# A change to a kernel

A Trainium2 kernel in Tile for eight cores. Each change is traced through the code before it is run; then its result is given, and at the end why.

## The inputs

From the reference program:

~~~python
D_MODEL = 1024
BATCH = 1
SEQ = 1024
DEPTH = 1
CHUNK = 64
RNN_WIDTH = 1024
RNN_HEADS = 8
RNN_HEAD_DIM = RNN_WIDTH // RNN_HEADS
CONV_WIDTH = 4
LRU_C = 8.0
SGU_WIDTH = 1024
SGU_GROUPS = 8
SGU_GROUP_DIM = SGU_WIDTH // SGU_GROUPS
SGU_BLOCK = 2 * CHUNK
D_FF = 3 * D_MODEL
FFN_CONV_WIDTH = 3
N_BRANCHES = 2
N_MOD = 6
EPS = 1e-6
IN_COLS = 2 * RNN_WIDTH + 2 * SGU_WIDTH + N_BRANCHES * D_MODEL
kernel_name = "hybrid_rglru_sgu_convffn_block"
_drawn_inputs = setup_float32
def setup_float32(seed: int = 0) -> dict:
    key = jax.random.key(0)
    ks = jax.random.split(key, 26)
    def nrm(k, shape, scale):
        return jax.random.normal(k, shape, jnp.float32) * scale
    a_c = jax.random.uniform(ks[12], (DEPTH, RNN_WIDTH), jnp.float32, 0.9, 0.999)
    s = a_c ** (1.0 / LRU_C)
    lru_lambda = jnp.log(s) - jnp.log1p(-s)
    return {
        "x": nrm(ks[0], (BATCH, SEQ, D_MODEL), 1.0),
        "c": nrm(ks[1], (BATCH, D_MODEL), 1.0),
        "w_ada": nrm(ks[2], (DEPTH, D_MODEL, N_MOD * D_MODEL), D_MODEL ** -0.5),
        "b_ada": nrm(ks[3], (DEPTH, N_MOD * D_MODEL), 0.02),
        "norm_mix_g": 1.0 + nrm(ks[4], (DEPTH, D_MODEL), 0.05),
        "w_in": nrm(ks[5], (DEPTH, D_MODEL, IN_COLS), D_MODEL ** -0.5),
        "rnn_conv_w": nrm(ks[6], (DEPTH, CONV_WIDTH, RNN_WIDTH), CONV_WIDTH ** -0.5),
        "rnn_conv_b": nrm(ks[7], (DEPTH, RNN_WIDTH), 0.02),
        "lru_w_a": nrm(ks[8], (DEPTH, RNN_HEADS, RNN_HEAD_DIM, RNN_HEAD_DIM), RNN_HEAD_DIM ** -0.5),
        "lru_b_a": nrm(ks[9], (DEPTH, RNN_WIDTH), 0.02),
        "lru_w_x": nrm(ks[10], (DEPTH, RNN_HEADS, RNN_HEAD_DIM, RNN_HEAD_DIM), RNN_HEAD_DIM ** -0.5),
        "lru_b_x": nrm(ks[11], (DEPTH, RNN_WIDTH), 0.02),
        "lru_lambda": lru_lambda,
        "sgu_ln_g": 1.0 + nrm(ks[13], (DEPTH, SGU_WIDTH), 0.05),
        "sgu_ln_b": nrm(ks[14], (DEPTH, SGU_WIDTH), 0.02),
        "sgu_w_s": nrm(ks[15], (DEPTH, SGU_GROUPS, SGU_BLOCK, SGU_BLOCK), SGU_BLOCK ** -0.5),
        "sgu_b_s": 1.0 + nrm(ks[16], (DEPTH, SGU_GROUPS, SGU_BLOCK), 0.1),
        "w_branch_a": nrm(ks[17], (DEPTH, RNN_WIDTH, D_MODEL), RNN_WIDTH ** -0.5),
        "w_branch_b": nrm(ks[18], (DEPTH, SGU_WIDTH, D_MODEL), SGU_WIDTH ** -0.5),
        "w_out": nrm(ks[19], (DEPTH, D_MODEL, D_MODEL), D_MODEL ** -0.5),
        "norm_ffn_g": 1.0 + nrm(ks[20], (DEPTH, D_MODEL), 0.05),
        "w_up": nrm(ks[21], (DEPTH, D_MODEL, 2 * D_FF), D_MODEL ** -0.5),
        "ffn_conv_w": nrm(ks[22], (DEPTH, FFN_CONV_WIDTH, 2 * D_FF), FFN_CONV_WIDTH ** -0.5),
        "ffn_conv_b": nrm(ks[23], (DEPTH, 2 * D_FF), 0.02),
        "w_down": nrm(ks[24], (DEPTH, D_FF, D_MODEL), D_FF ** -0.5),
        "norm_final_g": 1.0 + nrm(ks[25], (D_MODEL,), 0.05),
    }
def setup_float32(seed=0):
    import zlib
    import numpy as np
    out = dict(_drawn_inputs(seed))
    spreads = {}
    factors = {'lru_b_a': 38.301,
     'lru_b_x': 8.0,
     'sgu_ln_g': 6.996,
     'sgu_ln_b': 28.588,
     'ffn_conv_b': 6.072,
     'rnn_conv_b': 3.577,
     'sgu_b_s': 3.564,
     'norm_ffn_g': 2.725}
    for name, (base, spread) in spreads.items():
        noise = np.random.default_rng([zlib.crc32(name.encode()), seed]).standard_normal(out[name].shape)
        drawn = base * np.exp(spread * noise) if base else spread * noise
        out[name] = __import__('jax').numpy.asarray(drawn.astype(out[name].dtype))
    for name, factor in factors.items():
        out[name] = (out[name] * factor).astype(out[name].dtype)
    return out
def setup_inputs():
    return {k: jnp.asarray(v).astype(jnp.bfloat16) for k, v in setup_float32(0).items()}
~~~

## The kernel

This version passes the check below.

~~~python
from concourse import mybir, bass, masks
from concourse.libnrt import PhysicalAddress, get_dma_mask_from_physical, logical_to_physical_core_id
BF = mybir.dt.bfloat16
F32 = mybir.dt.float32
AF = mybir.ActivationFunctionType
OP = mybir.AluOpType
SH = ("core_a", "core_b", "hbm")
EPS = 1e-6
def input_shard_spec():
    return {
        "rnn_conv_w": (None, None, SH),
        "rnn_conv_b": (None, SH),
        "lru_w_a": (None, SH, None, None),
        "lru_b_a": (None, SH),
        "lru_w_x": (None, SH, None, None),
        "lru_b_x": (None, SH),
        "lru_lambda": (None, SH),
        "sgu_ln_g": (None, SH),
        "sgu_ln_b": (None, SH),
        "sgu_w_s": (None, SH, None, None),
        "sgu_b_s": (None, SH, None),
    }
def kernel(tc, ins, outs):
    nc = tc.nc
    V, S, G, T = nc.vector, nc.scalar, nc.gpsimd, nc.tensor
    out = outs[0]
    def bc(ap, shape):
        return ap.to_broadcast(shape)
    def dep(later, earlier, reason):
        tc.add_manual_dep(
            later.ins, earlier.ins.name,
            mybir.DependencyInfo(mybir.DependencyClass.Sync, mybir.DependencyReason.DATA), reason=reason)
    with tc.sbuf_pool(name="sb", bufs=1) as pool, tc.psum_pool(name="ps", bufs=1) as pp, \
            tc.manual_schedule():
        def tl(shape, dt=BF, name=None, tag=None, bufs=None):
            kw = {}
            if tag is not None:
                kw["tag"] = tag
            if bufs is not None:
                kw["bufs"] = bufs
            return pool.tile(shape, dt, name=name, **kw)
        cnt = [0]
        def ps(tag="mm", shape=(128, 512), bufs=None, dt=F32):
            bufs = {"mm": 5, "bb": 2, "sm": 1}[tag]
            cnt[0] += 1
            return pp.tile(list(shape), dt, name=f"p{cnt[0]}_{tag}", tag=tag, bufs=bufs)
        e0r = tl([128, 8, 2], F32, "e0r")
        e1r = tl([128, 8, 4], F32, "e1r")
        str_ = [tl([128, 8, 24], F32, f"str{w}") for w in range(2)]
        yar = [tl([128, 8, 64], BF, f"yar{w}") for w in range(2)]
        ubr = [tl([128, 8, 64], BF, f"ubr{w}") for w in range(2)]
        tgr = [tl([128, 8, 2, 64], BF, f"tgr{w}") for w in range(2)]
        H2 = [tl([128, 8, 8, 64], BF, f"H2{w}") for w in range(2)]
        acr = [[tl([128, 8, 64], BF, f"acr{w}{j}") for j in range(3)] for w in range(2)]
        shared = [e0r, e1r, *str_, *yar, *ubr, *tgr, *H2, *acr[0], *acr[1]]
        with tc.collective(replica_groups=[list(range(8))], shared_outs=[s[:] for s in shared], sems=28) as cc:
            si = [0]
            def xch(dst, src, a2a):
                sem = cc.sems[si[0]]
                si[0] += 1
                if a2a:
                    pat = dict(rearrange="R p S f -> S p R f")
                else:
                    pat = dict(repeat="R p f -> S p R f")
                inc = cc.remote_dma_broadcast_einops(dst, src, remote_sem=sem, **pat)
                cc.wait_inc(sem, inc, acquire=[dst])
                return cc.last_trigger
            inflight = []
            def load(dst, src, nbytes, lim=1100000):
                d_ = nc.sync.dma_start(out=dst, in_=src)
                tot = nbytes
                for e, nb in reversed(inflight):
                    tot += nb
                    if tot > lim:
                        dep(d_, e, "bounded load depth")
                        break
                inflight.append((d_, nbytes))
                return d_
            X = ins["x"][0]
            wada = ins["w_ada"][0].rearrange("(k p) c -> p k c", p=128)
            bada = ins["b_ada"][0].rearrange("(a p) -> a p", p=128)
            win = ins["w_in"][0].rearrange("(k p) c -> p k c", p=128)
            rowsL = tl([9, 128], BF, "rowsL")
            rowsE = tl([10, 128], BF, "rowsE")
            rowsA = tl([7, 128], BF, "rowsA")
            rowsB = tl([2, 128], BF, "rowsB")
            rowsC = tl([20, 128], BF, "rowsC")
            fcr = tl([4, 2, 384], BF, "fcr")
            lwa = tl([128, 128], BF, "lwa")
            lwx = tl([128, 128], BF, "lwx")
            ws = tl([128, 128], BF, "ws")
            bsr = tl([1, 128], BF, "bsr")
            fcw = ins["ffn_conv_w"][0].rearrange("t (s c) -> t s c", s=2)
            fcb = ins["ffn_conv_b"][:, :].rearrange("t (s c) -> t s c", s=2)
            xo = tl([128, 1024], BF, "xo")
            xo_src = X.rearrange("(w t) d -> w t d", w=2)
            S.dma_start(out=rowsL[0:8, :], in_=ins["c"][0].rearrange("(a p) -> a p", p=128))
            S.dma_start(out=rowsL[8:9, :], in_=ins["lru_lambda"][:, :])
            pid = nc.sync.partition_id()
            for w in range(2):
                load(xo[w * 64:(w + 1) * 64, :], xo_src[w, bass.ds(pid * 64, 64), :], 131072)
            ada1 = tl([128, 8, 256], BF, "ada1", tag="ada", bufs=2)
            for hh in range(2):
                load(ada1[:, 4 * hh:4 * hh + 4, :], wada[:, 4 * hh:4 * hh + 4, bass.ds(pid * 256, 256)], 262144,
                     lim=2000000)
            nc.sync.dma_start(out=rowsE[0:8, :], in_=ins["norm_mix_g"][0].rearrange("(a p) -> a p", p=128))
            nc.sync.dma_start(out=rowsE[8:10, :], in_=bada[bass.ds(pid * 2, 2), :])
            w_sec = {}
            winT = tl([128, 6144], BF, "winT", tag="win")
            def load_sec(nm, base, width):
                o = {"xr": 0, "zv": 1024, "gr": 2048, "zu": 3072, "g": 4096}[nm]
                w_sec[nm] = winT[:, o:o + 8 * width].rearrange("p (k c) -> p k c", k=8)
                return [load(w_sec[nm][:, 4 * h:4 * h + 4, :], win[:, 4 * h:4 * h + 4, bass.ds(pid * width + base, width)],
                             256000) for h in range(2)]
            load_sec("xr", 0, 128)
            first_w = load_sec("zv", 3072, 128)[1]
            nc.sync.dma_start(out=lwa[:], in_=ins["lru_w_a"][0, 0])
            nc.sync.dma_start(out=lwx[:], in_=ins["lru_w_x"][0, 0])
            nc.sync.dma_start(out=ws[:], in_=ins["sgu_w_s"][0, 0])
            gr_w = load_sec("gr", 1024, 128)[1]
            load_sec("g", 4096, 256)
            second_w = load_sec("zu", 2048, 128)[0]
            nc.sync.dma_start(out=rowsC[0:8, :], in_=ins["norm_ffn_g"][0].rearrange("(a p) -> a p", p=128))
            nc.sync.dma_start(out=rowsC[8:16, :], in_=ins["norm_final_g"][:].rearrange("(a p) -> a p", p=128))
            nc.sync.dma_start(out=rowsC[16:20, :], in_=bada[bass.ds(pid * 4 + 16, 4), :])
            nc.sync.dma_start(out=fcr[0:3], in_=fcw[:, :, bass.ds(pid * 384, 384)])
            nc.sync.dma_start(out=fcr[3:4], in_=fcb[:, :, bass.ds(pid * 384, 384)])
            def load_big(src, nm, tag):
                wt = tl([128, 8, 1024], BF, nm, tag=tag)
                s = src.rearrange("(k p) c -> p k c", p=128)
                for i in range(8):
                    load(wt[:, i, :], s[:, i, :], 262144)
                return wt
            wB = load_big(ins["w_branch_b"][0], "wB", "wb")
            wA = load_big(ins["w_branch_a"][0], "wA", "wa")
            ada2 = []
            for hh in range(2):
                a2 = tl([128, 8, 256], BF, f"ada2{hh}", tag="ada", bufs=2)
                for h in range(2):
                    load(a2[:, 4 * h:4 * h + 4, :],
                         wada[:, 4 * h:4 * h + 4, bass.ds(pid * 512 + 2048 + hh * 256, 256)], 262144)
                ada2.append(a2)
            wO = load_big(ins["w_out"][0], "wO", "wo")
            wup = ins["w_up"][0].rearrange("(k p) (s c) -> p k s c", p=128, s=2)
            wu = tl([128, 8, 2, 384], BF, "wu")
            for kk in range(4):
                for s_ in range(2):
                    load(wu[:, 2 * kk:2 * kk + 2, s_, :], wup[:, 2 * kk:2 * kk + 2, s_, bass.ds(pid * 384, 384)],
                         200000)
            ones = tl([128, 512], BF, "ones")
            V.memset(ones[:], 1.0)
            identf = tl([128, 128], F32, "identf")
            masks.make_identity(nc, identf[:])
            ident = tl([128, 128], BF, "ident")
            V.tensor_copy(ident[:], identf[:])
            tril = tl([128, 128], BF, "tril")
            masks.make_lower_triangular(nc, tril[:])
            mhalf = tl([128, 4], F32, "mhalf")
            V.memset(mhalf[:], -0.5)
            epst = tl([128, 1], F32, "epst")
            V.memset(epst[:], EPS)
            dmy = tl([128, 2], F32, "dmy")
            V.memset(dmy[:], 0.5)
            for i, nm in enumerate(["rnn_conv_b", "lru_b_a", "lru_b_x"]):
                G.dma_start(out=rowsA[4 + i:5 + i, :], in_=ins[nm][:, :])
            G.dma_start(out=rowsA[0:4, :], in_=ins["rnn_conv_w"][0])
            def warm(n):
                p = ps("mm")
                for _ in range(n):
                    T.matmul(p[:], ones[:, 0:128], ones[:], start=True, stop=True)
            S.activation(dmy[:, 1:2], dmy[:, 0:1], AF.Gelu_apprx_tanh)
            warm(4)
            pL = ps("sm", bufs=2, dt=BF, shape=(128, 32))
            T.transpose(pL[:, 0:9], rowsL[:], ident[0:9, 0:9])
            colL = tl([128, 9], F32, "colL")
            V.tensor_copy(colL[:], pL[:, 0:9])
            th = tl([128, 8], F32, "th")
            S.activation(th[:], colL[:, 0:8], AF.Tanh, scale=0.5)
            cact = tl([128, 8], BF, "cact")
            V.scalar_tensor_tensor(cact[:], th[:], 1.0, colL[:, 0:8], OP.add, OP.mult)
            warm(7)
            colE = tl([128, 10], F32, "colE")
            sqj = tl([128, 1024], BF, "sqj", tag="F", bufs=3)
            ssq = tl([128, 2], F32, "ssq")
            V.scalar_tensor_tensor(sqj[:, 0:512], xo[:, 0:512], 1.0 / 1024, xo[:, 0:512], OP.mult, OP.mult,
                                   accum_out=ssq[:, 0:1])
            S.activation(sqj[:, 512:1024], xo[:, 512:1024], AF.Square, scale=1.0 / 32, accum_out=ssq[:, 1:2])
            V.scalar_tensor_tensor(ssq[:, 0:1], ssq[:, 0:1], EPS, ssq[:, 1:2], OP.add, OP.add)
            G.tensor_tensor(ssq[:, 0:1], ssq[:, 0:1], mhalf[:, 0:1], OP.pow)
            dg = tl([128, 128], BF, "dg")
            V.tensor_scalar(dg[:], ident[:], ssq[:, 0:1], None, OP.mult)
            def ada_mm(wt, psum, n, col0):
                for q in range(n):
                    for k in range(8):
                        T.matmul(psum[:, col0 + q:col0 + q + 1], wt[:, k, q * 128:(q + 1) * 128], cact[:, k:k + 1],
                                 start=(k == 0), stop=(k == 7))
            e0s = tl([128, 2], F32, "e0s")
            xn = [tl([128, 8, 64], BF, f"xn{w}", tag="xn", bufs=2) for w in range(2)]
            def own_t(w):
                pn = [ps(t, shape=(128, 256)) for t in ("bb", "mm")]
                for k in range(8):
                    T.matmul(pn[k // 4][:, (k % 4) * 64:(k % 4 + 1) * 64], xo[:, k * 128:(k + 1) * 128],
                             dg[:, w * 64:(w + 1) * 64], start=True, stop=True)
                S.activation(xn[w][:, 0:4, :], pn[0][:].rearrange("p (a b) -> p a b", b=64), AF.Copy)
                return V.tensor_copy(xn[w][:, 4:8, :], pn[1][:].rearrange("p (a b) -> p a b", b=64))
            def own_send(w, after=None, halves=(0, 1)):
                for h in halves:
                    t_ = xch(H2[w][:, :, 4 * h:4 * h + 4, :].rearrange("p r k t -> p r (k t)"),
                             xn[w][:, 4 * h:4 * h + 4, :].rearrange("p k t -> p (k t)"), False)
                    if h == 0 and after is not None:
                        dep(t_, after, "loads first")
            n0_op = own_t(0)
            pm1 = ps("sm", bufs=2, shape=(128, 8))
            ada_mm(ada1, pm1, 2, 0)
            pA = ps("mm", dt=BF, shape=(128, 32))
            T.transpose(pA[:, 0:10], rowsE[:], ident[0:10, 0:10])
            V.tensor_copy(colE[:], pA[:, 0:10])
            V.scalar_tensor_tensor(e0s[:], pm1[:, 0:2], 0.5, colE[:, 8:10], OP.mult, OP.add)
            n1_op = own_t(1)
            own_send(0, halves=(0,))
            xch(e0r[:], e0s[:], False)
            own_send(0, halves=(1,))
            for i, nm in enumerate(["sgu_ln_g", "sgu_ln_b"]):
                G.dma_start(out=rowsB[i:1 + i, :], in_=ins[nm][:, :])
            G.dma_start(out=bsr[:], in_=ins["sgu_b_s"][0])
            dep(first_w, n0_op, "exchange first")
            sp = tl([128, 1], F32, "sp")
            S.activation(dmy[:, 1:2], dmy[:, 0:1], AF.Softplus)
            S.activation(sp[:], colL[:, 8:9], AF.Softplus, scale=-1.0)
            gd = tl([128, 1], F32, "gd")
            S.activation(gd[:], colL[:, 8:9], AF.Gelu_apprx_tanh)
            sp2 = tl([128, 1], F32, "sp2")
            V.tensor_scalar(sp2[:], sp[:], 2.0, None, OP.mult)
            sp4 = tl([128, 1], F32, "sp4")
            V.tensor_scalar(sp4[:], sp[:], -4.0, None, OP.mult)
            warm(12)
            A1 = tl([128, 8], F32, "A1")
            B1 = tl([128, 8], F32, "B1")
            V.scalar_tensor_tensor(A1[:].rearrange("p (a b) -> p a b", b=2), e0r[:, 4:8, :], 1.0,
                                   colE[:, 0:8].rearrange("p (a b) -> p a b", b=2), OP.add, OP.mult)
            V.tensor_copy(B1[:].rearrange("p (a b) -> p a b", b=2), e0r[:, 0:4, :])
            hcar = tl([128, 1], F32, "hcar")
            hTs = {}
            def modulate(w, k, eng):
                h_ = tl([128, 512], BF, f"hT{w}{k}", tag=f"hT{k}", bufs=2)
                src = H2[w][:, :, k, :]
                dst = h_[:].rearrange("p (r t) -> p r t", t=64)
                if eng is S:
                    S.activation(dst, src, AF.Identity, bias=B1[:, k:k + 1], scale=A1[:, k:k + 1])
                else:
                    eng.tensor_scalar(dst, src, A1[:, k:k + 1], B1[:, k:k + 1], OP.mult, OP.add)
                hTs.setdefault(w, {})[k] = h_
            def sec_mm(w, nm, c0=0):
                p = ps("mm")
                for k in range(8):
                    T.matmul(p[:], w_sec[nm][:, k, c0:c0 + 128], hTs[w][k][:], start=(k == 0), stop=(k == 7))
                return p
            st8 = {0: {}, 1: {}}
            hx = tl([128, 3], F32, "hx")
            hh = tl([128, 3], F32, "hh")
            def rnn_halo():
                V.tensor_scalar(hh[:], hx[:], cw[0], None, OP.mult)
                V.scalar_tensor_tensor(hh[:, 0:2], hx[:, 1:3], cw[1], hh[:, 0:2], OP.mult, OP.add)
                V.scalar_tensor_tensor(hh[:, 0:1], hx[:, 2:3], cw[2], hh[:, 0:1], OP.mult, OP.add)
            def rnn_mm(w):
                p = sec_mm(w, "xr")
                c1 = tl([128, 512], BF, f"c1{w}", tag="c1")
                S.activation(c1[:], p[:], AF.Identity, bias=cb, scale=cw[3])
                st8[w]["px"], st8[w]["c1"] = p, c1
            def rnn_cv(w):
                p, c1 = st8[w]["px"], st8[w]["c1"]
                xc = tl([128, 512], BF, f"xc{w}", tag="xc")
                if w == 1:
                    V.tensor_tensor(c1[:, 0:3], c1[:, 0:3], hh[:], OP.add)
                V.scalar_tensor_tensor(c1[:, 1:512], p[:, 0:511], cw[2], c1[:, 1:512], OP.mult, OP.add)
                V.scalar_tensor_tensor(c1[:, 2:512], p[:, 0:510], cw[1], c1[:, 2:512], OP.mult, OP.add)
                V.scalar_tensor_tensor(xc[:, 3:512], p[:, 0:509], cw[0], c1[:, 3:512], OP.mult, OP.add)
                V.tensor_copy(xc[:, 0:3], c1[:, 0:3])
                if w == 0:
                    V.tensor_copy(hx[:], p[:, 509:512])
                st8[w]["xc"] = xc
            def zv_mm(w):
                p = ps("mm")
                hT = hTs[w]
                for t in range(4):
                    for k in range(8):
                        T.matmul(p[:, t * 128:(t + 1) * 128], hT[k][:, t * 128:(t + 1) * 128], w_sec["zv"][:, k, :],
                                 start=(k == 0), stop=(k == 7))
                v = tl([128, 4, 128], BF, f"v{w}", tag="v", bufs=2)
                S.activation(v[:].rearrange("p a b -> p (a b)"), p[:], AF.Gelu_apprx_tanh)
                st8[w]["v"] = v
            def zv_stats(w):
                v = st8[w]["v"]
                st = tl([128, 24], F32, f"st{w}", tag="st", bufs=2)
                for t in range(4):
                    V.bn_stats(st[:, t * 6:(t + 1) * 6], v[:, t, :])
                xch(str_[w][:], st[:], False)
            def rnn_b(w):
                d = st8[w]
                xc = d["xc"]
                pr = ps("mm")
                T.matmul(pr[:], lwa[:], xc[:], start=True, stop=True)
                pi = ps("mm")
                T.matmul(pi[:], lwx[:], xc[:], start=True, stop=True)
                tr = tl([128, 512], F32, f"tr{w}", tag="tr")
                ti = tl([128, 512], BF, f"ti{w}", tag="ti")
                t_ = tl([128, 512], F32, f"t{w}", tag="t_")
                S.activation(tr[:], pr[:], AF.Tanh, bias=hba[:, 0:1], scale=0.5)
                S.activation(ti[:], pi[:], AF.Tanh, bias=hba[:, 1:2], scale=0.5)
                S.activation(t_[:], tr[:], AF.Tanh, bias=sp2[:], scale=sp2[:])
                V.scalar_tensor_tensor(ti[:], ti[:], 1.0, xc[:], OP.add, OP.mult)
                d.update(tr=tr, ti=ti, t_=t_)
            def rnn_exp(w):
                tr = st8[w]["tr"]
                S.activation(tr[:], tr[:], AF.Exp, bias=sp4[:], scale=sp4[:])
            def rnn_act(w):
                d = st8[w]
                tr, t_ = d["tr"], d["t_"]
                S.activation(t_[:], t_[:], AF.Sqrt, scale=0.25)
            def rnn_c1(w):
                d = st8[w]
                V.scalar_tensor_tensor(d["t_"][:], d["tr"][:], 1.0, d["t_"][:], OP.add, OP.mult)
                V.tensor_tensor(d["t_"][:], d["t_"][:], d["ti"][:], OP.mult)
            def rnn_c2(w):
                d = st8[w]
                h = tl([128, 512], F32, f"h{w}", tag="h")
                init = 0.0 if w == 0 else hcar[:]
                V.tensor_tensor_scan(h[:], d["tr"][:], d["t_"][:], init, OP.mult, OP.add)
                d["h"] = h
            def rnn_c3(w):
                d = st8[w]
                h = d["h"]
                yg = tl([128, 8, 64], BF, f"yg{w}", tag="yg", bufs=1)
                (G, V)[w].tensor_tensor(yg[:].rearrange("p a b -> p (a b)"), h[:], d["gr"][:], OP.mult)
                xch(yar[w][:], yg[:], True)
                if w == 0:
                    V.tensor_copy(hcar[:], h[:, 511:512])
            def sec(w, nm, c0=0, key=None):
                st8[w]["p" + (key or nm)] = sec_mm(w, nm, c0)
            def gelu_of(w, nm):
                g = tl([128, 512], BF, f"{nm}_{w}", tag=f"gl{nm}", bufs=2)
                S.activation(g[:], st8[w]["p" + nm][:], AF.Gelu_apprx_tanh)
                st8[w][nm] = g
            def gate_mm(w, b):
                sec(w, "g", b * 128, f"g{b}")
            def gate_act(w, b):
                if b == 0:
                    st8[w]["tg"] = tl([128, 8, 2, 64], BF, f"tg{w}", tag="tg", bufs=1)
                tg = st8[w]["tg"]
                p = st8[w][f"pg{b}"]
                S.activation(tg[:, :, b, :], p[:].rearrange("p (s f) -> p s f", f=64), AF.Tanh, scale=0.5)
                if b == 1:
                    xch(tgr[w][:].rearrange("p s b f -> p s (b f)"), tg[:].rearrange("p s b f -> p s (b f)"), True)
            def sgu_norm1(w):
                mv = tl([128, 4, 2], F32, f"mv{w}", tag="mv")
                rs = tl([128, 4], F32, f"rs{w}", tag="rs")
                for t in range(4):
                    V.bn_aggr(mv[:, t, :], str_[w][:, :, t * 6:(t + 1) * 6])
                V.tensor_scalar(rs[:], mv[:, :, 1], EPS, None, OP.add)
                G.tensor_tensor(rs[:], rs[:], mhalf[:], OP.pow)
                st8[w]["mv"], st8[w]["rs"] = mv, rs
            def sgu_norm2(w):
                v, mv, rs = st8[w]["v"], st8[w]["mv"], st8[w]["rs"]
                for t in range(4):
                    G.tensor_scalar(v[:, t, :], v[:, t, :], mv[:, t, 0:1], rs[:, t:t + 1], OP.subtract, OP.mult)
            def mix_mm(w):
                v = st8[w]["v"]
                p = ps("mm")
                for t in range(4):
                    T.matmul(p[:, t * 128:(t + 1) * 128], v[:, t, :], wsT[:], start=True, stop=True)
                st8[w]["pmix"] = p
            def mix_ev(w):
                p = st8[w]["pmix"]
                sg = tl([128, 512], BF, f"sg{w}", tag="sg")
                V.scalar_tensor_tensor(sg[:].rearrange("p (a b) -> p a b", b=128),
                                       p[:].rearrange("p (a b) -> p a b", b=128), lng,
                                       bc(Cb[:, None, :], [128, 4, 128]), OP.mult, OP.add)
                ub = tl([128, 8, 64], BF, f"ub{w}", tag="ub", bufs=1)
                V.tensor_tensor(ub[:].rearrange("p a b -> p (a b)"), sg[:], st8[w]["zu"][:], OP.mult)
                xch(ubr[w][:], ub[:], True)
            for k, e_ in enumerate((V, V, V, G, S, V, V, V)):
                modulate(0, k, e_)
            own_send(1, gr_w)
            pP = ps("sm", dt=BF, shape=(128, 16))
            T.transpose(pP[:, 0:7], rowsA[:], ident[0:7, 0:7])
            colA = tl([128, 10], F32, "colA")
            V.tensor_copy(colA[:, 0:7], pP[:, 0:7])
            cw = [colA[:, i:1 + i] for i in range(4)]
            cb = colA[:, 4:5]
            lng, lnb = colA[:, 8:9], colA[:, 9:10]
            hba = tl([128, 2], F32, "hba")
            V.tensor_scalar(hba[:], colA[:, 5:7], 0.5, None, OP.mult)
            rnn_mm(0)
            rnn_cv(0)
            V.tensor_tensor(ws[:], ws[:], tril[:], OP.mult)
            rnn_halo()
            zv_mm(0)
            zv_stats(0)
            sec(0, "gr")
            gelu_of(0, "gr")
            rnn_b(0)
            rnn_exp(0)
            pW = ps("sm", dt=BF, shape=(128, 136))
            T.transpose(pW[:, 0:128], ws[:], ident[:])
            T.transpose(pW[:, 128:130], rowsB[:], ident[0:2, 0:2])
            wsT = tl([128, 128], BF, "wsT")
            V.tensor_copy(wsT[:], pW[:, 0:128])
            V.tensor_copy(colA[:, 8:10], pW[:, 128:130])
            gate_mm(0, 0)
            pC = ps("sm", bufs=2, shape=(128, 256))
            T.matmul(pC[:, 0:128], ones[:, 0:128], wsT[:], start=True, stop=True)
            T.matmul(pC[:, 128:256], ones[0:1, 0:128], bsr[:], start=True, stop=True)
            Cb = tl([128, 128], F32, "Cb")
            V.tensor_copy(Cb[:], pC[:, 128:256])
            V.scalar_tensor_tensor(Cb[:], pC[:, 0:128], lnb, Cb[:], OP.mult, OP.add)
            for k, e_ in enumerate((G, G, G, G, V, V, V, V)):
                modulate(1, k, e_)
            gate_act(0, 0)
            gate_mm(0, 1)
            sgu_norm1(0)
            gate_act(0, 1)
            sgu_norm2(0)
            rnn_act(0)
            rnn_c1(0)
            sec(0, "zu")
            pD = ps("sm", bufs=2, dt=BF, shape=(128, 64))
            T.transpose(pD[:, 0:20], rowsC[:], ident[0:20, 0:20])
            for i in range(6):
                T.transpose(pD[:, 20 + 4 * i:24 + 4 * i], fcr[:, i // 3, (i % 3) * 128:(i % 3 + 1) * 128],
                            ident[0:4, 0:4])
            colC = tl([128, 44], F32, "colC")
            V.tensor_copy(colC[:], pD[:, 0:44])
            xoT = tl([128, 8, 2, 64], BF, "xoT")
            pX = ps("bb", dt=BF, shape=(128, 1024), bufs=2)
            for k in range(8):
                T.transpose(pX[:, k * 128:(k + 1) * 128], xo[:, k * 128:(k + 1) * 128], ident[:])
            V.tensor_copy(xoT[:].rearrange("p k w t -> p (k w t)"), pX[:])
            gelu_of(0, "zu")
            rnn_mm(1)
            mix_mm(0)
            rnn_c2(0)
            rnn_c3(0)
            mix_ev(0)
            rnn_cv(1)
            zv_mm(1)
            zv_stats(1)
            sec(1, "gr")
            gelu_of(1, "gr")
            rnn_b(1)
            rnn_exp(1)
            rnn_act(1)
            sec(1, "zu")
            gelu_of(1, "zu")
            x2 = [tl([128, 8, 64], F32, f"x2{w}") for w in range(2)]
            r64 = lambda a: a.rearrange("p (a b) -> p a b", b=64)
            f3 = lambda a: a.rearrange("p a b c -> p (a b) c")
            def ws_half(p, wt, rhs, h):
                for m in range(4):
                    for k in range(8):
                        T.matmul(p[:, m * 64:(m + 1) * 64], wt[:, k, (4 * h + m) * 128:(4 * h + m + 1) * 128],
                                 rhs[:, k, :], start=(k == 0), stop=(k == 7))
            mp = {}
            hs = (slice(0, 4), slice(4, 8))
            def branch_mm(w, b, halves=(0, 1)):
                for h in halves:
                    p = ps(("bb", "mm")[h], shape=(128, 256))
                    ws_half(p, (wA, wB)[b], (yar, ubr)[b][w], h)
                    mp[(w, b, h)] = r64(p[:])
            mpart = {}
            def merge(w, b, last):
                tg = f3(tgr[w][:, 4 * b:4 * b + 4])
                m1 = tl([128, 8, 64], F32, f"m{b}{w}", tag="F", bufs=3)
                mpart[(w, b)] = m1
                if last:
                    mp[w] = tl([128, 8, 64], BF, f"mm{w}", tag="m", bufs=2)
                for i, h in enumerate(hs):
                    V.scalar_tensor_tensor(m1[:, h, :], tg[:, h, :], 1.0, mp[(w, b, i)], OP.add, OP.mult)
                    if last:
                        V.tensor_tensor(mp[w][:, h, :], m1[:, h, :], mpart[(w, 1 - b)][:, h, :], OP.add)
            def outproj(w):
                po = [ps(t, shape=(128, 256)) for t in ("bb", "mm")]
                for ph in ((0, 0), (0, 1), (1, 0), (1, 1)):
                    kh, mh = ph
                    for m in range(4):
                        for k in range(4 * kh, 4 * kh + 4):
                            T.matmul(po[mh][:, m * 64:(m + 1) * 64],
                                     wO[:, k, (4 * mh + m) * 128:(4 * mh + m + 1) * 128], mp[w][:, k, :],
                                     start=(m == 0 and k == 0), stop=(k == 7), skip_group_check=True)
                mp[(w, "o")] = po
            def addres(dst, po, gate, res, sq, nm):
                for i, h in enumerate(hs):
                    t1 = tl([128, 4, 64], F32, f"{nm}{i}", tag="H", bufs=2)
                    V.tensor_tensor(t1[:], r64(po[i][:]), bc(gate[:, h, None], [128, 4, 64]), OP.mult)
                    V.tensor_tensor(dst[:, h, :], t1[:], res[:, h, :], OP.add)
                    S.activation(sq[:, h, :], dst[:, h, :], AF.Square)
            def resid(w):
                sq = tl([128, 8, 64], BF, f"sq{w}", tag="sq", bufs=2)
                addres(x2[w], mp[(w, "o")], hg1, xoT[:, :, w, :], sq, f"bt{w}")
                mp[(w, "sq")] = sq
            def ymul(w):
                y = tl([128, 8, 64], F32, f"y{w}", tag="F", bufs=3)
                V.tensor_tensor(y[:], x2[w][:], bc(A2[:, :, None], [128, 8, 64]), OP.mult)
                mp[(w, "y")] = y
            def ssum(w):
                p = ps("sm", bufs=2, shape=(128, 66))
                sq = mp[(w, "sq")]
                for k in range(8):
                    T.matmul(p[0:64, 64:65], sq[:, k, :], ones[:, 0:1], start=(k == 0), stop=(k == 7))
                rv = tl([64, 1], F32, f"rv{w}", tag="rv", bufs=2)
                V.tensor_scalar(rv[:], p[0:64, 64:65], 1.0 / 1024, EPS, OP.mult, OP.add)
                G.tensor_tensor(rv[:], rv[:], mhalf[0:64, 0:1], OP.pow)
                mp[(w, "ss")] = (p, rv)
            def rdiag(w):
                dd = tl([64, 64], BF, f"dd{w}", tag="dd", bufs=2)
                V.tensor_scalar(dd[:], ident[0:64, 0:64], mp[(w, "ss")][1][:], None, OP.mult)
                mp[(w, "dd")] = dd
            def h2_(w):
                p = mp[(w, "ss")][0]
                y = mp[(w, "y")]
                T.matmul(p[:, 0:64], ones[0:64, 0:128], mp[(w, "dd")][:], start=True, stop=True)
                h2 = tl([128, 8, 64], BF, f"h2{w}", tag="h2", bufs=1)
                for h in hs:
                    V.tensor_tensor(y[:, h, :], y[:, h, :], bc(p[:, None, 0:64], [128, 4, 64]), OP.mult)
                    V.tensor_tensor(h2[:, h, :], y[:, h, :], bc(B2[:, h, None], [128, 4, 64]), OP.add)
                    xch(H2[w][:, :, h, :].rearrange("p r k t -> p r (k t)"),
                        h2[:, h, :].rearrange("p k t -> p (k t)"), False)
            branch_mm(0, 1)
            sgu_norm1(1)
            sgu_norm2(1)
            hg1 = tl([128, 8], F32, "hg1")
            A2 = tl([128, 8], F32, "A2")
            B2 = tl([128, 8], F32, "B2")
            g2 = tl([128, 8], F32, "g2")
            r4 = lambda a: a.rearrange("p (a b) -> p a b", b=4)
            branch_mm(0, 0)
            merge(0, 1, False)
            merge(0, 0, True)
            pm2 = ps("sm", bufs=2, shape=(128, 8))
            for hh in range(2):
                ada_mm(ada2[hh], pm2, 2, 2 * hh)
            e1s = tl([128, 4], F32, "e1s")
            V.scalar_tensor_tensor(e1s[:], pm2[:, 0:4], 0.5, colC[:, 16:20], OP.mult, OP.add)
            xch(e1r[:], e1s[:], False)
            gate_mm(1, 0)
            gate_act(1, 0)
            mix_mm(1)
            rnn_c1(1)
            rnn_c2(1)
            mix_ev(1)
            rnn_c3(1)
            gate_mm(1, 1)
            gate_act(1, 1)
            V.tensor_scalar(r4(hg1[:]), e1r[:, 0:2, :], 0.5, None, OP.mult)
            V.tensor_copy(r4(B2[:]), e1r[:, 2:4, :])
            V.scalar_tensor_tensor(r4(A2[:]), e1r[:, 4:6, :], 1.0, r4(colC[:, 0:8]), OP.add, OP.mult)
            V.tensor_copy(r4(g2[:]), e1r[:, 6:8, :])
            outproj(0)
            resid(0)
            branch_mm(1, 1)
            ssum(0)
            ymul(0)
            rdiag(0)
            branch_mm(1, 0, (0,))
            merge(1, 1, False)
            h2_(0)
            branch_mm(1, 0, (1,))
            merge(1, 0, True)
            outproj(1)
            resid(1)
            wD = [None] * 3
            def load_down(j, tag):
                wt = tl([128, 8, 1024], BF, f"wD{j}", tag=tag)
                s = ins["w_down"][0].rearrange("(r j p) c -> j p r c", j=3, p=128)
                for i in range(8):
                    load(wt[:, i, :], s[j, :, i, :], 262144)
                wD[j] = wt
            load_down(0, "wa")
            load_down(1, "wb")
            load_down(2, "wo")
            halo = [None] * 6
            zbs, cvs = {}, {}
            cc4 = lambda i, t: colC[:, 20 + 4 * i + t:21 + 4 * i + t]
            def up_mm(w, j, s_):
                i = s_ * 3 + j
                n = 6 * w + 2 * j + s_
                p = ps("mm")
                for k in range(8):
                    T.matmul(p[:], wu[:, k, s_, j * 128:(j + 1) * 128], H2[w][:, :, k, :],
                             start=(k == 0), stop=(k == 7))
                a = tl([128, 512], BF, f"fa{w}{i}", tag=["c1", "xc", "ti", "fa"][n % 4])
                S.activation(a[:], p[:], AF.Identity, bias=cc4(i, 3), scale=cc4(i, 2))
                zbs[(w, i)] = (p, a)
            def up_cv(w, j, s_):
                i = s_ * 3 + j
                p, a = zbs[(w, i)]
                if w == 1:
                    V.scalar_tensor_tensor(a[:, 0:1], halo[i][:, 1:2], cc4(i, 1), a[:, 0:1], OP.mult, OP.add)
                    V.scalar_tensor_tensor(a[:, 0:2], halo[i][:], cc4(i, 0), a[:, 0:2], OP.mult, OP.add)
                V.scalar_tensor_tensor(a[:, 1:512], p[:, 0:511], cc4(i, 1), a[:, 1:512], OP.mult, OP.add)
                V.scalar_tensor_tensor(a[:, 2:512], p[:, 0:510], cc4(i, 0), a[:, 2:512], OP.mult, OP.add)
                if w == 0:
                    halo[i] = tl([128, 2], F32, f"halo{i}")
                    V.tensor_copy(halo[i][:], p[:, 510:512])
                cvs[(w, i)] = a
            def up_gelu(w, j):
                g = tl([128, 512], BF, f"fg{w}{j}", tag=["sg", "fg"][(3 * w + j) % 2])
                S.activation(g[:], cvs[(w, j)][:], AF.Gelu_apprx_tanh)
                cvs[(w, j, "g")] = g
            def up_mul(w, j):
                ac = tl([128, 8, 64], BF, f"ac{w}{j}", tag="ac", bufs=3)
                V.tensor_tensor(ac[:].rearrange("p a b -> p (a b)"), cvs[(w, j, "g")][:], cvs[(w, 3 + j)][:], OP.mult)
                xch(acr[w][j][:], ac[:], True)
            def phaseC(w, j):
                up_mm(w, j, 0)
                up_cv(w, j, 0)
                up_mm(w, j, 1)
                up_gelu(w, j)
                up_cv(w, j, 1)
                up_mul(w, j)
            def down(p, w, j):
                for h in range(2):
                    for m in range(4):
                        for k in range(8):
                            T.matmul(p[h][:, m * 64:(m + 1) * 64],
                                     wD[j][:, k, (4 * h + m) * 128:(4 * h + m + 1) * 128], acr[w][j][:, k, :],
                                     start=(j == 0 and m == 0 and k == 0), stop=(j == 2 and k == 7),
                                     skip_group_check=True)
            def final_a(w, p):
                x3 = tl([128, 8, 64], BF, f"x3{w}", tag="m", bufs=2)
                sq = tl([128, 8, 64], BF, f"fsq{w}", tag="sq", bufs=2)
                addres(x3, p, g2, x2[w], sq, f"ft{w}")
                return x3, sq
            def final_b(w, x3, sq):
                pt = ps("mm")
                p2 = ps("sm", bufs=2, shape=(128, 8))
                for k in range(8):
                    hf, kk = k // 4, k % 4
                    T.matmul(pt[hf * 64:(hf + 1) * 64, kk * 128:(kk + 1) * 128], x3[:, k, :], dgF[:, k, :],
                             start=True, stop=True)
                for hf in range(2):
                    for k in range(8):
                        T.matmul(p2[hf * 64:(hf + 1) * 64, 0:1], sq[:, k, :], ones[:, 0:1],
                                 start=(k == 0), stop=(k == 7))
                rv = tl([128, 1], F32, f"frv{w}", tag="frv", bufs=2)
                S.activation(rv[:], p2[:, 0:1], AF.Sqrt, bias=epst[:], scale=1.0 / 1024)
                V.reciprocal(rv[:], rv[:])
                o = tl([128, 512], BF, f"o{w}", tag="o", bufs=1)
                S.activation(o[:, 0:256], pt[:, 0:256], AF.Copy, scale=rv[:])
                V.tensor_scalar(o[:, 256:512], pt[:, 256:512], rv[:], None, OP.mult)
                fr = H2[w][:].rearrange("p r k t -> p r (k t)")
                near, far = cc.sems[si[0]], cc.sems[si[0] + 1]
                si[0] += 2
                for arm in tc.SwitchCoreId([mybir.EngineType.Pool], n=256):
                    rank = arm.logical % 8
                    phys = [logical_to_physical_core_id(arm.logical - rank + r, arm.node_id_4, trn_type="TRN2")
                            for r in range(8)]
                    mask = [get_dma_mask_from_physical(p_, phys[0]) for p_ in phys]
                    pa = PhysicalAddress.from_phys(phys[0])
                    if rank == 0:
                        for sem, rr, in ((near, range(1, 4)), (far, range(4, 8))):
                            cc.wait_inc(sem, sum(bin(mask[r]).count("1") for r in rr),
                                        acquire=[fr[:, rr[0]:rr[-1] + 1, :]])
                    else:
                        cc.remote_dma(fr[:, rank, :], o[:], remote_sem=(near, far)[rank // 4], pid=pa.pnc,
                                      routing_id=pa.rid, dma_engine_mask=mask[rank])
                for src, r0, r1 in ((o[:, None, :], 0, 1), (fr[:, 1:4, :], 1, 4), (fr[:, 4:8, :], 4, 8)):
                    for hf in range(2):
                        dst = out[0, w * 512 + r0 * 64:w * 512 + r1 * 64, hf * 512:(hf + 1) * 512].rearrange(
                            "(r i) c -> i r c", i=64)
                        (nc.sync, nc.scalar)[hf * w].dma_start(out=dst, in_=src[hf * 64:(hf + 1) * 64])
            up_mm(0, 0, 0)
            ssum(1)
            ymul(1)
            up_cv(0, 0, 0)
            rdiag(1)
            up_mm(0, 0, 1)
            up_gelu(0, 0)
            h2_(1)
            up_cv(0, 0, 1)
            up_mul(0, 0)
            dgF = tl([128, 8, 128], BF, "dgF")
            for k in range(8):
                G.tensor_scalar(dgF[:, k, :], ident[:], colC[:, 8 + k:9 + k], None, OP.mult)
            phaseC(0, 1)
            phaseC(0, 2)
            phaseC(1, 0)
            phaseC(1, 1)
            pd0 = [ps(t, shape=(128, 256)) for t in ("bb", "mm")]
            down(pd0, 0, 0)
            phaseC(1, 2)
            down(pd0, 0, 1)
            down(pd0, 0, 2)
            f0 = final_a(0, pd0)
            pd1 = [ps(t, shape=(128, 256)) for t in ("bb", "mm")]
            down(pd1, 1, 0)
            final_b(0, *f0)
            down(pd1, 1, 1)
            down(pd1, 1, 2)
            f1 = final_a(1, pd1)
            final_b(1, *f1)
~~~

## The check

Each version is built for the chip and then run in the instruction-level simulator with its race detector on. The run must end, and the outputs must be finite and agree with the reference within bounds. A version can fail by a data race, a semaphore race, a deadlock, NaN or inf, wrong values, a read of memory that it has not written, or a refusal by the build. The simulator fills memory that was never written with NaN and refuses most reads of bytes that still belong to an earlier tile. Tile gives a tile its slot at its first write; tiles of one tag take their slots in the order in which the code first writes them, while other ready work may be reordered; a deadlock over slots is found when the kernel is built. The race detector takes semaphore waits and drains, with what follows from them, as order. Queue order serves between TensorE's matmuls and transposes, except in the row-tile case below; on another engine it does not order a compute instruction's write after an earlier compute instruction's read, whatever the distance. It also counts as data races, when nothing orders them, two engines on one PSUM bank and 32-partition quadrant, reads included; two matmuls from different row tiles of one tiling mode into one bank and quadrant; and two Pool instructions in which different Q7 cores both read or both write the same 16 partitions, the cores being counted from each operand's start partition. A wait on an engine's compute instruction covers its earlier compute instructions. Most reads of SBUF or PSUM bytes last written under another tensor's name are refused, padding included.

## Change 1, to the kernel above

~~~diff
--- before.py
+++ after.py
@@ -52,8 +52,9 @@
         tgr = [tl([128, 8, 2, 64], BF, f"tgr{w}") for w in range(2)]
         H2 = [tl([128, 8, 8, 64], BF, f"H2{w}") for w in range(2)]
         acr = [[tl([128, 8, 64], BF, f"acr{w}{j}") for j in range(3)] for w in range(2)]
-        shared = [e0r, e1r, *str_, *yar, *ubr, *tgr, *H2, *acr[0], *acr[1]]
-        with tc.collective(replica_groups=[list(range(8))], shared_outs=[s[:] for s in shared], sems=28) as cc:
+        rsr = [tl([128, 8, 1], F32, f"rsr{w}") for w in range(2)]
+        shared = [*rsr, e0r, e1r, *str_, *yar, *ubr, *tgr, *H2, *acr[0], *acr[1]]
+        with tc.collective(replica_groups=[list(range(8))], shared_outs=[s[:] for s in shared], sems=30) as cc:
             si = [0]
             def xch(dst, src, a2a):
                 sem = cc.sems[si[0]]
@@ -467,16 +468,20 @@
                     ws_half(p, (wA, wB)[b], (yar, ubr)[b][w], h)
                     mp[(w, b, h)] = r64(p[:])
             mpart = {}
+            def m_mul(w, b, i, last=False):
+                if i == 0:
+                    mpart[(w, b)] = tl([128, 8, 64], F32, f"m{b}{w}", tag="F", bufs=3)
+                    if last:
+                        mp[w] = tl([128, 8, 64], BF, f"mm{w}", tag="m", bufs=2)
+                tg = f3(tgr[w][:, 4 * b:4 * b + 4])
+                V.scalar_tensor_tensor(mpart[(w, b)][:, hs[i], :], tg[:, hs[i], :], 1.0, mp[(w, b, i)], OP.add, OP.mult)
+            def m_add(w, b, i):
+                V.tensor_tensor(mp[w][:, hs[i], :], mpart[(w, b)][:, hs[i], :], mpart[(w, 1 - b)][:, hs[i], :], OP.add)
             def merge(w, b, last):
-                tg = f3(tgr[w][:, 4 * b:4 * b + 4])
-                m1 = tl([128, 8, 64], F32, f"m{b}{w}", tag="F", bufs=3)
-                mpart[(w, b)] = m1
-                if last:
-                    mp[w] = tl([128, 8, 64], BF, f"mm{w}", tag="m", bufs=2)
-                for i, h in enumerate(hs):
-                    V.scalar_tensor_tensor(m1[:, h, :], tg[:, h, :], 1.0, mp[(w, b, i)], OP.add, OP.mult)
+                for i in range(2):
+                    m_mul(w, b, i, last)
                     if last:
-                        V.tensor_tensor(mp[w][:, h, :], m1[:, h, :], mpart[(w, 1 - b)][:, h, :], OP.add)
+                        m_add(w, b, i)
             def outproj(w):
                 po = [ps(t, shape=(128, 256)) for t in ("bb", "mm")]
                 for ph in ((0, 0), (0, 1), (1, 0), (1, 1)):
@@ -514,16 +519,22 @@
                 dd = tl([64, 64], BF, f"dd{w}", tag="dd", bufs=2)
                 V.tensor_scalar(dd[:], ident[0:64, 0:64], mp[(w, "ss")][1][:], None, OP.mult)
                 mp[(w, "dd")] = dd
+            def h2_bc(w):
+                T.matmul(mp[(w, "ss")][0][:, 0:64], ones[0:64, 0:128], mp[(w, "dd")][:], start=True, stop=True)
+                mp[(w, "h2")] = tl([128, 8, 64], BF, f"h2{w}", tag="h2", bufs=1)
+            def h2_mul(w, h):
+                y = mp[(w, "y")]
+                V.tensor_tensor(y[:, h, :], y[:, h, :], bc(mp[(w, "ss")][0][:, None, 0:64], [128, 4, 64]), OP.mult)
+            def h2_add(w, h):
+                h2 = mp[(w, "h2")]
+                V.tensor_tensor(h2[:, h, :], mp[(w, "y")][:, h, :], bc(B2[:, h, None], [128, 4, 64]), OP.add)
+                xch(H2[w][:, :, h, :].rearrange("p r k t -> p r (k t)"),
+                    h2[:, h, :].rearrange("p k t -> p (k t)"), False)
             def h2_(w):
-                p = mp[(w, "ss")][0]
-                y = mp[(w, "y")]
-                T.matmul(p[:, 0:64], ones[0:64, 0:128], mp[(w, "dd")][:], start=True, stop=True)
-                h2 = tl([128, 8, 64], BF, f"h2{w}", tag="h2", bufs=1)
+                h2_bc(w)
                 for h in hs:
-                    V.tensor_tensor(y[:, h, :], y[:, h, :], bc(p[:, None, 0:64], [128, 4, 64]), OP.mult)
-                    V.tensor_tensor(h2[:, h, :], y[:, h, :], bc(B2[:, h, None], [128, 4, 64]), OP.add)
-                    xch(H2[w][:, :, h, :].rearrange("p r k t -> p r (k t)"),
-                        h2[:, h, :].rearrange("p k t -> p (k t)"), False)
+                    h2_mul(w, h)
+                    h2_add(w, h)
             branch_mm(0, 1)
             sgu_norm1(1)
             sgu_norm2(1)
@@ -556,15 +567,22 @@
             V.tensor_copy(r4(g2[:]), e1r[:, 6:8, :])
             outproj(0)
             resid(0)
+            ymul(0)
             branch_mm(1, 1)
+            merge(1, 1, False)
             ssum(0)
-            ymul(0)
             rdiag(0)
             branch_mm(1, 0, (0,))
-            merge(1, 1, False)
-            h2_(0)
+            h2_bc(0)
             branch_mm(1, 0, (1,))
-            merge(1, 0, True)
+            h2_mul(0, hs[0])
+            m_mul(1, 0, 0, True)
+            h2_add(0, hs[0])
+            m_add(1, 0, 0)
+            h2_mul(0, hs[1])
+            m_mul(1, 0, 1)
+            h2_add(0, hs[1])
+            m_add(1, 0, 1)
             outproj(1)
             resid(1)
             wD = [None] * 3
@@ -625,28 +643,44 @@
                                      wD[j][:, k, (4 * h + m) * 128:(4 * h + m + 1) * 128], acr[w][j][:, k, :],
                                      start=(j == 0 and m == 0 and k == 0), stop=(j == 2 and k == 7),
                                      skip_group_check=True)
-            def final_a(w, p):
-                x3 = tl([128, 8, 64], BF, f"x3{w}", tag="m", bufs=2)
+            pz = tl([128, 8, 64, 2], BF, "pz")
+            xz = tl([128, 8, 64, 2], BF, "xz")
+            def final_x(w):
+                pt = [ps("mm", shape=(128, 256)) for _ in range(2)]
+                for hf in range(2):
+                    G.tensor_copy(xz[:, hs[hf], :, hf], x2[w][:, hs[hf], :])
+                for kk in range(4):
+                    for hf in range(2):
+                        T.matmul(pt[kk // 2][:, (kk % 2) * 128:(kk % 2 + 1) * 128], f2(xz[:, 4 * hf + kk]),
+                                 dgF[:, 4 * hf + kk, :], start=(kk % 2 == 0 and hf == 0), stop=False,
+                                 skip_group_check=True)
+                return pt
+            f2 = lambda a: a.rearrange("p a b -> p (a b)")
+            def final_a(w, p, pt):
+                x3 = tl([128, 8, 64], F32, f"x3{w}", tag="F", bufs=3)
                 sq = tl([128, 8, 64], BF, f"fsq{w}", tag="sq", bufs=2)
-                addres(x3, p, g2, x2[w], sq, f"ft{w}")
-                return x3, sq
-            def final_b(w, x3, sq):
-                pt = ps("mm")
+                q = tl([128, 512], BF, f"q{w}", tag="q", bufs=1)
+                for i, h in enumerate(hs):
+                    S.activation(pz[:, h, :, i], r64(p[i][:]), AF.Copy)
+                    t1 = tl([128, 4, 64], F32, f"ft{w}{i}", tag="H", bufs=2)
+                    V.tensor_tensor(t1[:], r64(p[i][:]), bc(g2[:, h, None], [128, 4, 64]), OP.mult)
+                    V.tensor_tensor(x3[:, h, :], t1[:], x2[w][:, h, :], OP.add)
+                    if i == 0:
+                        S.activation(sq[:, h, :], x3[:, h, :], AF.Square)
+                    for kk in range(4):
+                        T.matmul(pt[kk // 2][:, (kk % 2) * 128:(kk % 2 + 1) * 128], f2(pz[:, 4 * i + kk]),
+                                 dgG[:, 4 * i + kk, :], start=False, stop=(i == 1), skip_group_check=True)
+                S.activation(q[:, 0:256], pt[0][:], AF.Copy)
+                V.tensor_copy(q[:, 256:512], pt[1][:])
+                S.activation(sq[:, hs[1], :], x3[:, hs[1], :], AF.Square)
+                return q, sq
+            def final_b(w, q, sq):
                 p2 = ps("sm", bufs=2, shape=(128, 8))
                 for k in range(8):
-                    hf, kk = k // 4, k % 4
-                    T.matmul(pt[hf * 64:(hf + 1) * 64, kk * 128:(kk + 1) * 128], x3[:, k, :], dgF[:, k, :],
-                             start=True, stop=True)
-                for hf in range(2):
-                    for k in range(8):
-                        T.matmul(p2[hf * 64:(hf + 1) * 64, 0:1], sq[:, k, :], ones[:, 0:1],
-                                 start=(k == 0), stop=(k == 7))
+                    T.matmul(p2[:, 0:1], bc(sq[:, k, :, None], [128, 64, 2]), ones[:, 0:1], start=(k == 0), stop=(k == 7))
                 rv = tl([128, 1], F32, f"frv{w}", tag="frv", bufs=2)
                 S.activation(rv[:], p2[:, 0:1], AF.Sqrt, bias=epst[:], scale=1.0 / 1024)
                 V.reciprocal(rv[:], rv[:])
-                o = tl([128, 512], BF, f"o{w}", tag="o", bufs=1)
-                S.activation(o[:, 0:256], pt[:, 0:256], AF.Copy, scale=rv[:])
-                V.tensor_scalar(o[:, 256:512], pt[:, 256:512], rv[:], None, OP.mult)
                 fr = H2[w][:].rearrange("p r k t -> p r (k t)")
                 near, far = cc.sems[si[0]], cc.sems[si[0] + 1]
                 si[0] += 2
@@ -661,26 +695,35 @@
                             cc.wait_inc(sem, sum(bin(mask[r]).count("1") for r in rr),
                                         acquire=[fr[:, rr[0]:rr[-1] + 1, :]])
                     else:
-                        cc.remote_dma(fr[:, rank, :], o[:], remote_sem=(near, far)[rank // 4], pid=pa.pnc,
+                        cc.remote_dma(fr[:, rank, :], q[:], remote_sem=(near, far)[rank // 4], pid=pa.pnc,
                                       routing_id=pa.rid, dma_engine_mask=mask[rank])
-                for src, r0, r1 in ((o[:, None, :], 0, 1), (fr[:, 1:4, :], 1, 4), (fr[:, 4:8, :], 4, 8)):
-                    for hf in range(2):
-                        dst = out[0, w * 512 + r0 * 64:w * 512 + r1 * 64, hf * 512:(hf + 1) * 512].rearrange(
-                            "(r i) c -> i r c", i=64)
-                        (nc.sync, nc.scalar)[hf * w].dma_start(out=dst, in_=src[hf * 64:(hf + 1) * 64])
+                xch(rsr[w][:], rv[:], False)
+                V.tensor_scalar(fr[:, 0, :], q[:], rv[:], None, OP.mult)
+                for r, e_ in ((1, V), (2, V), (3, S), (4, V), (5, S), (6, V), (7, V)):
+                    if e_ is S:
+                        S.activation(fr[:, r, :], fr[:, r, :], AF.Copy, scale=rsr[w][:, r, :])
+                    else:
+                        e_.tensor_scalar(fr[:, r, :], fr[:, r, :], rsr[w][:, r, :], None, OP.mult)
+                for n_, (r0, r1) in enumerate(((0, 4), (4, 6), (6, 8))):
+                    dst = out[0, w * 512 + r0 * 64:w * 512 + r1 * 64, :].rearrange("(r i) (h c) -> (i h) r c", i=64, h=2)
+                    (nc.sync, nc.scalar)[w * (n_ % 2)].dma_start(out=dst, in_=fr[:, r0:r1, :])
             up_mm(0, 0, 0)
             ssum(1)
             ymul(1)
+            rdiag(1)
             up_cv(0, 0, 0)
-            rdiag(1)
             up_mm(0, 0, 1)
             up_gelu(0, 0)
             h2_(1)
             up_cv(0, 0, 1)
             up_mul(0, 0)
             dgF = tl([128, 8, 128], BF, "dgF")
+            dgG = tl([128, 8, 128], BF, "dgG")
+            G.memset(pz[:], 0.0)
+            G.memset(xz[:], 0.0)
             for k in range(8):
                 G.tensor_scalar(dgF[:, k, :], ident[:], colC[:, 8 + k:9 + k], None, OP.mult)
+                G.tensor_scalar(dgG[:, k, :], ident[:], colC[:, 8 + k:9 + k], g2[:, k:k + 1], OP.mult, OP.mult)
             phaseC(0, 1)
             phaseC(0, 2)
             phaseC(1, 0)
@@ -689,12 +732,14 @@
             down(pd0, 0, 0)
             phaseC(1, 2)
             down(pd0, 0, 1)
+            pt0 = final_x(0)
             down(pd0, 0, 2)
-            f0 = final_a(0, pd0)
             pd1 = [ps(t, shape=(128, 256)) for t in ("bb", "mm")]
             down(pd1, 1, 0)
+            f0 = final_a(0, pd0, pt0)
+            down(pd1, 1, 1)
             final_b(0, *f0)
-            down(pd1, 1, 1)
+            pt1 = final_x(1)
             down(pd1, 1, 2)
-            f1 = final_a(1, pd1)
+            f1 = final_a(1, pd1, pt1)
             final_b(1, *f1)
~~~

### Trace

1. Hunks, in order.
   - New `rsr` ([128,8,1] F32, twice) joins `shared`; `sems` goes from 28 to 30.
   - `merge` is split into `m_mul`/`m_add`, and `h2_` into `h2_bc`/`h2_mul`/`h2_add`.
   - The w=1 merge and the w=0 `h2` are interleaved on Vector, and `ymul(0)` moves up. This touches tags F, m, h2 and sm.
   - New `pz` and `xz` ([128,8,64,2] BF) and `final_x`. `final_a` accumulates into two `mm` banks and emits unnormalised `q`. `final_b` sends `q`, broadcasts `rv` into `rsr`, scales `fr` in place and stores with a new output pattern.
   - `rdiag(1)` moves before `up_cv(0,0,0)`. `dgG` and two Pool memsets are added, and the tail order changes.

2. Semaphores. Exchanges: own `H2` 4, `e0r` 1, `str_` 2, `tgr` 2, `yar` 2, `ubr` 2, `e1r` 1, second `H2` 4, `acr` 6, making 24. `final_b(0)` takes 24 and 25 for near/far and 26 for `rsr`; `final_b(1)` takes 27, 28 and 29. That is 30, each index used once, so no wait can be met by another stream's increment.

3. SBUF. Growth is `pz` 2048 + `xz` 2048 + `dgG` 2048 bytes, plus two small `rsr`; `q` replaces `o` at 1024. The large tiles (three 16 KiB weights, `winT` 12 KiB, `wu` 12 KiB, `H2` 16 KiB, `hT` 16 KiB, ada 8 KiB and the rest) total roughly 190 KiB, about 195 after the change. The Trainium skill gives about 208 KiB usable. There is room.

4. Tag F, three slots, first-write order: `sqj`, `m10`, `m00`, `y0`, `m11`, `m01`, `y1`, `x30`, `x31`. `y0` needs `sqj` gone, which is early. `m11` and `m01` need `m10` and `m00`, both consumed by `merge(0,0,True)`. `y1` needs a slot, and `y0` ends at `h2_add(0, hs[1])`, earlier in the code. `x30` and `x31` follow the w=1 merge. Tag m now has only `mm0` and `mm1` in two slots. No cycle.

5. Does the interleave starve an engine? Vector meets `h2_mul(0, hs[0])`, which needs `h2_bc(0)` on the PE, which needs `rdiag(0)`. That sits earlier on Vector, after `merge(1,1,False)`. That merge needs `branch_mm(1, 1)`, issued on the PE before `ssum(0)`. `m_mul(1,0,0,True)` reads `mp[(1,0,0)]`, from `branch_mm(1, 0, (0,))`, earlier on the PE. `m_add` reads `mpart[(1,1)]`, already written. Every wait points backwards.
   The `bb` slots: `branch_mm(1,0,(0,))` needs the `outproj(0)` bank, released in `resid(0)`; `outproj(1)` needs the `branch_mm(1,1)` bank, released in `merge(1,1)`. Closed.

6. `mm` slots at the tail. First writes: `pd0[1]`, two for `phaseC(1,2)`, two for `pt0`, `pd1[1]`, two for `pt1`. When `pd1[1]` is written, `pd0[1]` and `pt0` are live (three), and the two `phaseC(1,2)` banks are free after their `up_cv`. Should strict rotation be supposed, the sixth tile would want the slot of `pd0[1]`. Its readers in `final_a(0)` need only `down(pd0, 0, 2)`, so at run time even that wait could be met; allocation from a free list removes the question. When `pt1` arrives, `pd0` and `pt0` have been consumed by `final_a(0)`. With `bb`, `pd0[0]` and `pd1[0]` fill the two slots.

7. Accumulation in `pt`. Bank 0 holds kk=0 and 1, each [128,256] tile having its own bank. `start=(kk % 2 == 0 and hf == 0)` fires once per bank. The skill's PSUM page says that clears the bits of the whole 2 KiB bank on the written quadrants. All 128 partitions are written, so kk=1, hf=0 finds clear bits and overwrites, and hf=1 adds. The later `pz` matmuls with `start=False` add. Every column 0:256 is written.

8. Values. `xz[:, hs[hf], :, hf]` fills slot hf for k in that half; the other slot is zero from `G.memset(xz[:], 0.0)`. The flattened stationary column is 2t+hf, so `pt[kk//2]` at partition 2t+hf receives feature hf*512+kk*128+c of x2 times final gain. `pz` adds the down output times `dgG` = gain times `g2`. The sum equals x3 times gain.
   `p2` uses `bc(sq[:, k, :, None], [128, 64, 2])`, so partition 2t+h holds token t's sum, matching `rv`. The store pattern `(r i) (h c) -> (i h) r c` has i step 1024 and h step 512, which merge as one step of 512 over 128. Matches. BF rounding of `xz`, `pz`, `dgG` and `q` adds only a few rounding errors.

9. Operands. The stationary operand with a zero step is three-dimensional. The Trainium skill describes operands as start address plus step/count pairs and gives no ban on zero steps there; the moving operand `H2[w][:, :, k, :]` is already three-dimensional against a flat output. How the builder derives M from such an operand is not printed, so some risk remains. Pool touches only SBUF in `xz`, `dgG` and the memsets. The pair of pointer scalars `colC` and `g2` is F32 for both.

10. Is one PSUM bank read by two engines? `S.activation(pz...)` and Vector's `t1` both read `p[i]`, with no data dependence between them. The Trainium skill counts read against read as a collision. Tile's tracker serialises any same-bank pair of two engines within a tensor, so an ordering is inserted. The `q` copies read `pt[0]` on Scalar and `pt[1]` on Vector, which are separate banks.

11. First reads and reuse. `dgG` is built after `g2`, and `f2` is bound before `final_x` runs. The w=1 rewrite of `xz` and `pz` follows PE reads that are tracked on the same tiles. On a nonzero rank, `fr[:, 1:8]` holds second-`H2` data, finite and written under that name; `fr[:, 0, :]` is written by Vector before the store.

12. Cross-core hazards. A remote `q` into core 0's `H2[w]` needs core 0's `up_mm` reads over. `q` depends on `down(..., w, 2)`, hence on core 0's `acr[w][2]` send, which follows those matmuls. On core 0, Vector's `fr[:, 0, :]` is a block no peer writes, and the in-place scaling of 1..7 follows the near/far acquire and the `rsr` acquire. `rsr[w]` is written once per rank, with no earlier reader.

13. Can the cores wait in a ring? Core 0's Pool waits for q(0) before its `rsr[0]` broadcast, and the others wait for that broadcast. The others sent q(0) before waiting, and q(0) needs only `acr[0]` exchanges already triggered. For w=1 the same chain repeats after the first is complete. No cycle.

14. Forecast: no fault was found. The riskiest access is the in-place scaling of `fr`, closed by `acquire=[fr[:, rr[0]:rr[-1] + 1, :]]` and the acquire on `rsr[w]`. The remaining doubts are the repeated stationary operand and the `mm` slots. The version should pass.

Verdict before the run: it passes the check (chance of passing: 77 in 100).

### Result

The version was refused by the build.

~~~text
AssertionError: matmul: the stationary operand (lhsT) lowers to [[512, 128], [1, 64], [0, 2]], which must be a [K, M] pattern with exactly one free dimension (got 3 dims including the partition dim); slice or rearrange lhsT so its free dims merge (the compiler back end: "RHS AP can only have one free dimension")
~~~

## Trying a fix

The message says that a stationary operand must have exactly one free dimension, and got [[512, 128], [1, 64], [0, 2]]. These numbers belong to `bc(sq[:, k, :, None], [128, 64, 2])` in the `p2` matmul of `final_b`: `sq` has a row of 8*64 = 512 elements, the 64 tokens step by 1, and the repeat of 2 steps by 0. Steps 1 and 0 cannot merge. Step 9 doubted this operand but left it open. The change's `p2` line set it off. One repair is to supply each token's square twice in adjacent memory, so that 128 columns form one run and partition 2t+h still holds token t's sum. Writing the squares doubled keeps the single matmul chain. The other new stationary operands, `f2(xz[...])` and `f2(pz[...])`, are contiguous pairs that merge to 128.

~~~diff
--- before.py
+++ after.py
@@ -659,5 +659,5 @@
             def final_a(w, p, pt):
                 x3 = tl([128, 8, 64], F32, f"x3{w}", tag="F", bufs=3)
-                sq = tl([128, 8, 64], BF, f"fsq{w}", tag="sq", bufs=2)
+                sq = tl([128, 8, 64, 2], BF, f"fsq{w}", tag=("tr", "h")[w])
                 q = tl([128, 512], BF, f"q{w}", tag="q", bufs=1)
                 for i, h in enumerate(hs):
@@ -667,5 +667,5 @@
                     V.tensor_tensor(x3[:, h, :], t1[:], x2[w][:, h, :], OP.add)
                     if i == 0:
-                        S.activation(sq[:, h, :], x3[:, h, :], AF.Square)
+                        S.activation(f3(sq[:, h]), bc(f2(x3[:, h, :])[:, :, None], [128, 256, 2]), AF.Square)
                     for kk in range(4):
                         T.matmul(pt[kk // 2][:, (kk % 2) * 128:(kk % 2 + 1) * 128], f2(pz[:, 4 * i + kk]),
@@ -673,10 +673,10 @@
                 S.activation(q[:, 0:256], pt[0][:], AF.Copy)
                 V.tensor_copy(q[:, 256:512], pt[1][:])
-                S.activation(sq[:, hs[1], :], x3[:, hs[1], :], AF.Square)
+                S.activation(f3(sq[:, hs[1]]), bc(f2(x3[:, hs[1], :])[:, :, None], [128, 256, 2]), AF.Square)
                 return q, sq
             def final_b(w, q, sq):
                 p2 = ps("sm", bufs=2, shape=(128, 8))
                 for k in range(8):
-                    T.matmul(p2[:, 0:1], bc(sq[:, k, :, None], [128, 64, 2]), ones[:, 0:1], start=(k == 0), stop=(k == 7))
+                    T.matmul(p2[:, 0:1], f2(sq[:, k]), ones[:, 0:1], start=(k == 0), stop=(k == 7))
                 rv = tl([128, 1], F32, f"frv{w}", tag="frv", bufs=2)
                 S.activation(rv[:], p2[:, 0:1], AF.Sqrt, bias=epst[:], scale=1.0 / 1024)
~~~

`f2(sq[:, k])` is one run of 128 elements, and the zero step moves to the input of the Square activations. The doubled tile takes 2048 bytes, exactly the size of the finished `tr` and `h` tiles whose slots it takes, so the SBUF total does not grow. Both halves are written before they are read. New risk lies in the broadcast input on Scalar; a fault in the new tail that the refusal hid remains possible. Chance of passing: 80 in 100.

The patched version passed the check.

The build accepts the stationary operand and the outputs agree, so the doubled squares and the broadcast input on Scalar both stand in simulation; the patched version was not run on a chip. The patch cures the fault for the check and keeps the single `p2` chain. It gives up no part of the change: Scalar writes each square twice, into slots whose earlier tiles are finished. No other printed operand needs mending.

## Why change 1 failed

The deciding rule comes from the message: lhsT has to be a `[K, M]` pattern with one free dimension. The two free dimensions here, 64 tokens and 2 copies, merge only if the outer step equals the inner step times the inner count, and the copy dimension at step 0 gives a product of 0. Before the change the operand was `sq[:, k, :]`, one run of 64, and two chains filled the two halves of `p2`.

On a chip. The build refuses this version, so no program exists and nothing reaches a chip.

The trace in hindsight. Step 9 went wrong. It reached the broadcast operand of `p2`, saw the zero step and three dimensions, and then let it through with some risk noted, because no ban was found and because `H2[w][:, :, k, :]` is also three-dimensional. That tile is the moving operand, so it says nothing about the stationary one.

The printed code offered a better comparison. The new stationary operands `f2(xz[:, 4 * hf + kk])` and `f2(pz[:, 4 * i + kk])` flatten to one free dimension, and the old `sq[:, k, :]` had one already. The `p2` operand alone could not be flattened. Step 14 named the doubt and still forecast a pass. The patched version gives `p2` the same flattened form.

Step 13 is also mistaken: core 0's Pool does not wait at near/far before its `rsr` broadcast. Here `cc.wait_inc` without `block_collective=True` executes nothing and holds later accesses to the acquired buffers, which the `rsr` broadcast does not touch. Its finding of no ring among the cores does not depend on that wait.

To carry over. When a change feeds a matmul a broadcast or otherwise reshaped lhsT, write out its step and count pairs and check that the free dimensions merge into one. A multi-dimensional rhs elsewhere in the kernel is no evidence that the stationary operand may have that shape.
